# Latency trims in the Mamba-2 block's first group, the state update's hand-off from Pool to PE, and the order of vector work in the attention output blocks

A Trainium2 kernel in raw Bass, reviewed for correctness before it was run.

## The reference

~~~python
import math
import jax
import jax.numpy as jnp
from jax import lax
import numpy as np
D_MODEL = 2048
BATCH = 1
SEQ = 256
DEPTH = 2
N_A = DEPTH // 2
N_B = DEPTH - N_A
EXPAND = 2
D_INNER = EXPAND * D_MODEL
SSM_HEAD_DIM = 64
N_SSM_HEADS = D_INNER // SSM_HEAD_DIM
D_STATE = 128
N_GROUPS = 8
HEADS_PER_GROUP = N_SSM_HEADS // N_GROUPS
CONV_W = 4
CONV_DIM = D_INNER + 2 * N_GROUPS * D_STATE
IN_DIM = D_INNER + CONV_DIM + N_SSM_HEADS
CHUNK = 128
DIFF_HEAD_DIM = 64
N_DIFF_HEADS = D_MODEL // (2 * DIFF_HEAD_DIM)
Q_BLOCK = 128
NUM_BUCKETS = 32
MAX_DISTANCE = 128
D_FF = 4 * D_MODEL
NORM_EPS = 1e-6
kernel_name = "yoco_mamba2_diffattn_block"
def rms_norm(x, w, eps=NORM_EPS):
    xf = x.astype(jnp.float32)
    y = xf * lax.rsqrt(jnp.mean(xf * xf, axis=-1, keepdims=True) + eps)
    return (y * w.astype(jnp.float32)).astype(x.dtype)
def sq_relu_mlp(u, w1, w2):
    return jnp.square(jax.nn.relu(u @ w1)) @ w2
def causal_depthwise_conv(x, w, b):
    out = lax.conv_general_dilated(
        x, w[:, None, :], window_strides=(1,), padding=[(CONV_W - 1, 0)],
        dimension_numbers=("NWC", "WIO", "NWC"), feature_group_count=x.shape[-1])
    return out + b
def ssd_chunked_scan(xs, dt, A, Bm, Cm):
    bsz, L = xs.shape[0], xs.shape[1]
    nc = L // CHUNK
    def to_chunks(t):
        return jnp.moveaxis(t.reshape((bsz, nc, CHUNK) + t.shape[2:]), 1, 0)
    causal = jnp.tril(jnp.ones((CHUNK, CHUNK), dtype=bool))[None, :, :, None, None]
    def step(state, inp):
        x, d, b, c = inp
        a = d * A
        cum = jnp.cumsum(a, axis=1)
        seg = cum[:, :, None] - cum[:, None, :]
        decay = jnp.where(causal, jnp.exp(jnp.where(causal, seg, 0.0)), 0.0)
        cb = jnp.einsum("bign,bjgn->bijg", c, b)
        y_intra = jnp.einsum("bijg,bijgr,bjgr,bjgrp->bigrp", cb, decay, d, x)
        y_inter = jnp.einsum("bign,bgrpn,bigr->bigrp", c, state, jnp.exp(cum))
        to_end = jnp.exp(cum[:, -1:] - cum) * d
        new_state = (state * jnp.exp(cum[:, -1])[..., None, None]
                     + jnp.einsum("bjgn,bjgr,bjgrp->bgrpn", b, to_end, x))
        return new_state, y_intra + y_inter
    state0 = jnp.zeros((bsz, N_GROUPS, HEADS_PER_GROUP, SSM_HEAD_DIM, D_STATE), jnp.float32)
    _, ys = lax.scan(step, state0, (to_chunks(xs), to_chunks(dt), to_chunks(Bm), to_chunks(Cm)))
    return jnp.moveaxis(ys, 0, 1).reshape(xs.shape)
def mamba2_mixer(u, in_proj, conv_w, conv_b, dt_bias, A_log, D_skip, gate_norm_w, out_proj):
    bsz, L, _ = u.shape
    zxbcdt = u @ in_proj
    z = zxbcdt[..., :D_INNER]
    xbc = zxbcdt[..., D_INNER:D_INNER + CONV_DIM]
    dt_raw = zxbcdt[..., D_INNER + CONV_DIM:]
    xbc = jax.nn.silu(causal_depthwise_conv(xbc, conv_w, conv_b))
    xs = xbc[..., :D_INNER].astype(jnp.float32).reshape(bsz, L, N_GROUPS, HEADS_PER_GROUP, SSM_HEAD_DIM)
    Bm = xbc[..., D_INNER:D_INNER + N_GROUPS * D_STATE].astype(jnp.float32).reshape(bsz, L, N_GROUPS, D_STATE)
    Cm = xbc[..., D_INNER + N_GROUPS * D_STATE:].astype(jnp.float32).reshape(bsz, L, N_GROUPS, D_STATE)
    dt = jax.nn.softplus(dt_raw.astype(jnp.float32) + dt_bias.astype(jnp.float32))
    dt = dt.reshape(bsz, L, N_GROUPS, HEADS_PER_GROUP)
    A = -jnp.exp(A_log.astype(jnp.float32)).reshape(N_GROUPS, HEADS_PER_GROUP)
    y = ssd_chunked_scan(xs, dt, A, Bm, Cm)
    y = y + D_skip.astype(jnp.float32).reshape(N_GROUPS, HEADS_PER_GROUP)[:, :, None] * xs
    y = y.reshape(bsz, L, D_INNER)
    g = y * jax.nn.silu(z.astype(jnp.float32))
    g = g.reshape(bsz, L, N_GROUPS, D_INNER // N_GROUPS)
    g = g * lax.rsqrt(jnp.mean(g * g, axis=-1, keepdims=True) + 1e-5)
    g = g.reshape(bsz, L, D_INNER) * gate_norm_w.astype(jnp.float32)
    return g.astype(u.dtype) @ out_proj
def t5_causal_bucket(dist):
    n = jnp.maximum(dist, 0)
    max_exact = NUM_BUCKETS // 2
    nf = jnp.maximum(n, 1).astype(jnp.float32)
    large = max_exact + (jnp.log(nf / max_exact) / math.log(MAX_DISTANCE / max_exact)
                         * (NUM_BUCKETS - max_exact)).astype(jnp.int32)
    large = jnp.minimum(large, NUM_BUCKETS - 1)
    return jnp.where(n < max_exact, n, large)
def diff_attention(u, k, v, w_q, lq1, lk1, lq2, lk2, subln_w, out_proj, rel_bias, lambda_init):
    bsz, S, _ = u.shape
    q = (u @ w_q).reshape(bsz, S, N_DIFF_HEADS, 2, DIFF_HEAD_DIM)
    lam = (jnp.exp(jnp.sum(lq1.astype(jnp.float32) * lk1.astype(jnp.float32)))
           - jnp.exp(jnp.sum(lq2.astype(jnp.float32) * lk2.astype(jnp.float32)))
           + lambda_init)
    scale = DIFF_HEAD_DIM ** -0.5
    kpos = jnp.arange(S, dtype=jnp.int32)
    def block(i):
        start = i * Q_BLOCK
        qb = lax.dynamic_slice_in_dim(q, start, Q_BLOCK, axis=1)
        logits = jnp.einsum("bqhcd,bkhcd->bhcqk", qb, k).astype(jnp.float32) * scale
        qpos = start + jnp.arange(Q_BLOCK, dtype=jnp.int32)
        dist = qpos[:, None] - kpos[None, :]
        bias = jnp.transpose(rel_bias[t5_causal_bucket(dist)], (2, 0, 1))
        logits = logits + bias.astype(jnp.float32)[None, :, None]
        logits = jnp.where((dist >= 0)[None, None, None], logits, -jnp.inf)
        p = jax.nn.softmax(logits, axis=-1)
        attn = p[:, :, 0] - lam * p[:, :, 1]
        return jnp.einsum("bhqk,bkhe->bqhe", attn.astype(v.dtype), v)
    o = lax.map(block, jnp.arange(S // Q_BLOCK))
    o = jnp.moveaxis(o, 0, 1).reshape(bsz, S, N_DIFF_HEADS, 2 * DIFF_HEAD_DIM)
    o = rms_norm(o, subln_w, eps=1e-5) * (1.0 - lambda_init)
    return o.reshape(bsz, S, D_MODEL) @ out_proj
def setup_inputs(seed: int = 0) -> dict:
    key = jax.random.key(seed)
    ks = jax.random.split(key, 32)
    f32 = jnp.float32
    def nrm(k, shape, fan_in):
        return jax.random.normal(k, shape, f32) * (fan_in ** -0.5)
    def gain(k, shape):
        return 1.0 + 0.05 * jax.random.normal(k, shape, f32)
    x = jax.random.normal(ks[0], (BATCH, SEQ, D_MODEL), f32)
    a_in_proj = nrm(ks[1], (N_A, D_MODEL, IN_DIM), D_MODEL)
    a_conv_w = nrm(ks[2], (N_A, CONV_W, CONV_DIM), CONV_W)
    a_conv_b = 0.01 * jax.random.normal(ks[3], (N_A, CONV_DIM), f32)
    dt0 = jnp.exp(jax.random.uniform(ks[4], (N_A, N_SSM_HEADS), f32, math.log(1e-3), math.log(1e-1)))
    a_dt_bias = dt0 + jnp.log(-jnp.expm1(-dt0))
    a_A_log = jnp.log(jax.random.uniform(ks[5], (N_A, N_SSM_HEADS), f32, 1.0, 16.0))
    a_D = gain(ks[6], (N_A, N_SSM_HEADS))
    a_gate_norm_w = gain(ks[7], (N_A, D_INNER))
    a_out_proj = nrm(ks[8], (N_A, D_INNER, D_MODEL), D_INNER)
    kv_norm_w = gain(ks[9], (D_MODEL,))
    w_k = nrm(ks[10], (D_MODEL, N_DIFF_HEADS * 2 * DIFF_HEAD_DIM), D_MODEL)
    w_v = nrm(ks[11], (D_MODEL, N_DIFF_HEADS * 2 * DIFF_HEAD_DIM), D_MODEL)
    rel_bias = 0.5 * jax.random.normal(ks[12], (NUM_BUCKETS, N_DIFF_HEADS), f32)
    b_w_q = nrm(ks[13], (N_B, D_MODEL, N_DIFF_HEADS * 2 * DIFF_HEAD_DIM), D_MODEL)
    b_lambda_q1 = 0.1 * jax.random.normal(ks[14], (N_B, DIFF_HEAD_DIM), f32)
    b_lambda_k1 = 0.1 * jax.random.normal(ks[15], (N_B, DIFF_HEAD_DIM), f32)
    b_lambda_q2 = 0.1 * jax.random.normal(ks[16], (N_B, DIFF_HEAD_DIM), f32)
    b_lambda_k2 = 0.1 * jax.random.normal(ks[17], (N_B, DIFF_HEAD_DIM), f32)
    b_subln_w = gain(ks[18], (N_B, 2 * DIFF_HEAD_DIM))
    b_out_proj = nrm(ks[19], (N_B, D_MODEL, D_MODEL), D_MODEL)
    norm_pre_mix = gain(ks[20], (DEPTH, D_MODEL))
    norm_post_mix = gain(ks[21], (DEPTH, D_MODEL))
    norm_pre_mlp = gain(ks[22], (DEPTH, D_MODEL))
    norm_post_mlp = gain(ks[23], (DEPTH, D_MODEL))
    mlp_w1 = nrm(ks[24], (DEPTH, D_MODEL, D_FF), D_MODEL)
    mlp_w2 = nrm(ks[25], (DEPTH, D_FF, D_MODEL), D_FF)
    return {
        "x": x,
        "a_in_proj": a_in_proj, "a_conv_w": a_conv_w, "a_conv_b": a_conv_b,
        "a_dt_bias": a_dt_bias, "a_A_log": a_A_log, "a_D": a_D,
        "a_gate_norm_w": a_gate_norm_w, "a_out_proj": a_out_proj,
        "kv_norm_w": kv_norm_w, "w_k": w_k, "w_v": w_v, "rel_bias": rel_bias,
        "b_w_q": b_w_q, "b_lambda_q1": b_lambda_q1, "b_lambda_k1": b_lambda_k1,
        "b_lambda_q2": b_lambda_q2, "b_lambda_k2": b_lambda_k2,
        "b_subln_w": b_subln_w, "b_out_proj": b_out_proj,
        "norm_pre_mix": norm_pre_mix, "norm_post_mix": norm_post_mix,
        "norm_pre_mlp": norm_pre_mlp, "norm_post_mlp": norm_post_mlp,
        "mlp_w1": mlp_w1, "mlp_w2": mlp_w2,
    }
def reference(x, a_in_proj, a_conv_w, a_conv_b, a_dt_bias, a_A_log, a_D, a_gate_norm_w, a_out_proj,
              kv_norm_w, w_k, w_v, rel_bias,
              b_w_q, b_lambda_q1, b_lambda_k1, b_lambda_q2, b_lambda_k2, b_subln_w, b_out_proj,
              norm_pre_mix, norm_post_mix, norm_pre_mlp, norm_post_mlp, mlp_w1, mlp_w2):
    bsz, S, _ = x.shape
    h = x
    k_shared = None
    v_shared = None
    for l in range(DEPTH):
        u = rms_norm(h, norm_pre_mix[l])
        if l < N_A:
            mix = mamba2_mixer(u, a_in_proj[l], a_conv_w[l], a_conv_b[l], a_dt_bias[l], a_A_log[l],
                               a_D[l], a_gate_norm_w[l], a_out_proj[l])
        else:
            if l == N_A:
                kv_in = rms_norm(h, kv_norm_w)
                k_shared = (kv_in @ w_k).reshape(bsz, S, N_DIFF_HEADS, 2, DIFF_HEAD_DIM)
                v_shared = (kv_in @ w_v).reshape(bsz, S, N_DIFF_HEADS, 2 * DIFF_HEAD_DIM)
            j = l - N_A
            lambda_init = 0.8 - 0.6 * math.exp(-0.3 * l)
            mix = diff_attention(u, k_shared, v_shared, b_w_q[j], b_lambda_q1[j], b_lambda_k1[j],
                                 b_lambda_q2[j], b_lambda_k2[j], b_subln_w[j], b_out_proj[j],
                                 rel_bias, lambda_init)
        h = h + rms_norm(mix, norm_post_mix[l])
        m = sq_relu_mlp(rms_norm(h, norm_pre_mlp[l]), mlp_w1[l], mlp_w2[l])
        h = h + rms_norm(m, norm_post_mlp[l])
    return h
_drawn_inputs = setup_inputs
def setup_inputs(seed=0):
    import zlib
    import numpy as np
    out = dict(_drawn_inputs(seed))
    spreads = {}
    factors = {'a_conv_b': 4.878, 'b_lambda_q1': 200.0, 'b_lambda_q2': 4.089}
    for name, (base, spread) in spreads.items():
        noise = np.random.default_rng([zlib.crc32(name.encode()), seed]).standard_normal(out[name].shape)
        drawn = base * np.exp(spread * noise) if base else spread * noise
        out[name] = jnp.asarray(drawn.astype(out[name].dtype))
    for name, factor in factors.items():
        out[name] = (out[name] * factor).astype(out[name].dtype)
    return out
~~~

## The kernel before

This version passed the check below.

Parts that the change does not touch are left out, as marked.

~~~python
from contextlib import ExitStack
import numpy as np
import concourse.bass as bass
from concourse import mybir
F32 = mybir.dt.float32
F32R = mybir.dt.float32r
I32 = mybir.dt.int32
BF16 = mybir.dt.bfloat16
ALU = mybir.AluOpType
ACT = mybir.ActivationFunctionType
AX = mybir.AxisListType.X
P = 128
D = 2048
S = 256
MT = S // P
DI = 2 * D
G = 8
R = 8
PD = 64
NS = 128
NH = G * R
TAPS = 4
# ... lines 23 to 26 left out
HEADS = 16
HG = 4
QG = HEADS // HG
DH = 64
FF = 4 * D
BLK = 512
KT = D // P
NT = D // BLK
PIECES = 4
BUCKETS = 32
MAX_DISTANCE = 128
LAMBDA_INIT = 0.8 - 0.6 * float(np.exp(-0.3))
MASKED = -1.0e30
LEAD = 4
SLAB = 1024
SMALL_LOADS = 9
RING = 4
UNIT = 512
X_PHASE, KV_PHASE, B_PHASE = 32, 32, (0, 0)
SLOT = SLAB + UNIT // 4
SHIFT = {"v": KV_PHASE // 4}
MLP_TURNS = ((4, 7), (5, 5), (6, 6), (7, 7), (4, 4), (5, 5), (6, 6), (7, 7))
TURN_BANKS = (((3, 3), (4, 4), (5, 5), (6, 6), (2, 2), (7, 7), (3, 3), (4, 4)), MLP_TURNS,
              ((5, 7), (6, 6), (2, 2), (7, 7), (5, 5), (6, 6), (2, 2), (7, 7)), MLP_TURNS)
SPREAD_BANK = (None, 6, 2, 6)
AWAKE_BANK = 2
END_BANKS = (1, 2, 3, 4)
X_PIECES = ((0, 256), (256, 512), (512, 1024), (1024, 1536), (1536, 2048))
X_PIECE = (0, 1, 2, 2, 3, 3, 4, 4)
H_PIECES = ((0, 128), (128, 256), (256, 512), (512, 1024), (1024, 1536), (1536, 2048))
H_PIECE = ((0, 1), (2, 2), (3, 3), (3, 3), (4, 4), (4, 4), (5, 5), (5, 5))
LAST_PARTS = ((0, 0, 512), (1, 0, 256), (1, 256, 512))
AWAKE, FIRST_AWAKE = 30, (10, 13, 8)
H_STEPS = MT * len(H_PIECES)
Y_SUMS = MT * NT + 1
SEED_BITS, SEED_SLOPE, SEED_PLUS = 0x5F1FFFF9, 0.703952253, 2.38924456
CUBIC = 0.375 ** 0.5
def bucket_bounds():
    exact = BUCKETS // 2
    n = np.arange(S)
    large = exact + (np.log(np.maximum(n, 1).astype(np.float32) / exact)
                     / np.float32(np.log(MAX_DISTANCE / exact)) * (BUCKETS - exact)).astype(np.int32)
    bucket = np.where(n < exact, n, np.minimum(large, BUCKETS - 1))
    return [int(np.argmax(bucket >= b)) for b in range(BUCKETS)] + [S]
class Plan:
# ... lines 72 to 75 left out
USUAL_PLAN = Plan((-7, -4, 0, 2), (-5, -2, 4, 6), (3, 5, 7, 9), (5, 7, 9, 11), (7, 9, 11, 13),
                  5, 6, (7, 2, 7, 2))
LAST_PLAN = Plan((-7, -4, 0, 2), (-5, -2, 4, 6), (3, 5, 7, 9), (5, 7, 9, 11), (7, 9, 11, 13),
# ... lines 79 to 129 left out
def build(nc, w, out):
# ... lines 131 to 138 left out
    MIX_FIRST = units(("xs", 5)) + units(("dt", 1)) + units(("xs", 8))[5:] + units(("bc", 4), ("z", 8))
    FIRST_TURNS = {0: (0, 1), 1: (2, 3), 2: (4,), 3: (5,), 4: (6, 7)}
    MIX_BODY = units(("xs", 8), ("bc", 4), ("acc", 8), ("z", 8))
    MIX_LAST = units(("xs", 8), ("bc", 4), ("z", 8), ("acc", 8))
    ACC = units(("acc", 8))
    MLP_FIRST = [(u, i) for i in range(3) for u in ("up", "next")] + units(("up", 8))[3:] + units(("next", 8))[3:]
    MLP_BODY = units(("acc0", 8), ("up0", 8), ("acc1", 8), ("up1", 8))
    MLP_LAST = units(("acc0", 8), ("acc1", 8))
    UP_BLOCK = {"up": 0, "next": 1, "up0": 2, "up1": 3}
    RS_SPREAD, RS_USED = ("next", 3), ("next", 4)
    MLP_X_TURNS = {("up", 0): 1, ("next", 0): 2, ("next", 1): 3, ("up", 2): 4, ("next", 2): 5, ("up", 3): 6, ("up", 4): 7}
    ATT_XK = {("q", 0): 1, ("q", 1): 2, ("q", 2): 3, ("q", 3): 4, ("q", 4): 5, ("q", 5): 6, ("q", 6): 7}
    ATT_X_TURNS = {("q", 0): 1, ("k", 0): 2, ("k", 1): 3, ("k", 2): 4, ("k", 3): 5, ("k", 4): 6, ("k", 5): 7}
    QKV = (("q", 8), ("k", 8), ("v", 8))
    QK_TURNED = [(u, i) for i in range(8) for u in ("q", "k")]
    ATT = (QK_TURNED + units(("v", 8)), units(*QKV, ("out0", 8)), units(*QKV), units(*QKV, ("out1", 8), ("out2", 8)))
    ATT_STARTS = tuple(sum(len(order) for order in ATT[:g]) for g in range(QG + 1))
    OUT_BLOCK = {"out0": 0, "out1": 1, "out2": 2}
    ADDED_BLOCKS = (0, 0, 1, 1)
    SPREAD = {True: ("z", 3), False: ("acc", 7)}
    STATE = {True: ("z", 6), False: ("z", 3)}
    SILU_BC = {True: ("z", 0), False: ("acc", 0)}
    UP_BANKS = ((0, 1), (2, 3))
    OUT_BANKS, MLP_OUT_BANKS, MIX_OUT_BANKS, MIX_LAST_BANKS = (3, 5, 3, 5), (4, 6, 4, 6), (3, 5, 0, 5), (0, 3, 5, 0)
    BANKS_OF = {mix: MIX_OUT_BANKS, mlp0: MLP_OUT_BANKS, att: OUT_BANKS, mlp1: MLP_OUT_BANKS}
    LAST_BANKS = {mix: (5, 6, 7), mlp0: (6, 7, 0), att: (5, 6, 7), mlp1: (6, 7, 0)}
    DECAY = {True: ("z", 4), False: ("acc", 3)}
    INTRA = {True: ("z", 4), False: ("acc", 7)}
    ctx = ExitStack()
    with ctx:
        def sb(name, shape, dt=F32, stack=ctx):
            return stack.enter_context(nc.sbuf_tensor(name, shape, dt))
        rooms = {}
        def halves(name, shape, phase, stack=ctx):
            n = shape[1] * shape[2]
            room = stack.enter_context(nc.sbuf_tensor(name, [P, 2 * n + phase // 4], F32R, align_bytes=UNIT))
# ... lines 175 to 179 left out
        def sem(name):
            return ctx.enter_context(nc.semaphore(name))
# ... lines 182 to 205 left out
        ps = ctx.enter_context(nc.psum_tensor("ps", [P, 8, BLK], F32))
# ... lines 207 to 220 left out
        cumb_room = mem.enter_context(nc.sbuf_tensor("cumb", [P, 2 * 4 * S], F32R, align_bytes=UNIT))
# ... lines 222 to 263 left out
        cum_dram = nc.dram_tensor("cum_scratch", [NH, S], F32, kind="Internal").ap()
        bias_dram = nc.dram_tensor("bias_scratch", [HEADS, P + S], F32, kind="Internal").ap()
        raw_in = [sem(f"raw_in{i}") for i in range(RING)]
        hi_ready, lo_ready, slab_used = sem("hi_ready"), sem("lo_ready"), sem("slab_used")
        consts_ready, small_in, norm_in = sem("consts_ready"), sem("small_in"), sem("norm_in")
        x_in = [sem(f"x_in{n}") for n in range(PIECES)]
        x_scaled = [sem(f"x_scaled{n}") for n in range(len(X_PIECES))]
        heads_in, rel_in, lam_in = sem("heads_in"), sem("rel_in"), sem("lam_in")
        par_t, par_ready = sem("par_t"), sem("par_ready")
        postw_in, cum_out, cumb_in, bias_out, tab_in = (
            sem("postw_in"), sem("cum_out"), sem("cumb_in"), sem("bias_out"), sem("tab_in"))
        y_zeroed, acc_added, part_done, part_added = sem("y_zeroed"), sem("acc_added"), sem("part_done"), sem("part_added")
        xt_first, x_first_hi, x_first_lo = sem("xt_first"), sem("x_first_hi"), sem("x_first_lo")
        y_sq, yw_ready, h_new, h_sq, rms_ready = sem("y_sq"), sem("yw_ready"), sem("h_new"), sem("h_sq"), sem("rms_ready")
        rows_cleared, summed, rooted = sem("rows_cleared"), sem("summed"), sem("rooted")
        xt_done, x_hi, x_lo = sem("xt_done"), sem("x_hi"), sem("x_lo")
        b_hi, h_ready, u_ready, u_low = sem("b_hi"), sem("h_ready"), sem("u_ready"), sem("u_low")
        xk_hi, xk_lo, rs_spread, rs_row_ready = sem("xk_hi"), sem("xk_lo"), sem("rs_spread"), sem("rs_row_ready")
        dve_chain, act_chain, pool_chain = sem("dve_chain"), sem("act_chain"), sem("pool_chain")
        dt_rows = sem("dt_rows")
        dt_done, dt_v, dt_e, dt_l, da_ready, cum_done, cum_ready = (
            sem("dt_done"), sem("dt_v"), sem("dt_e"), sem("dt_l"), sem("da_ready"), sem("cum_done"), sem("cum_ready"))
        cumt_done, cumt_ready, expd_ready = sem("cumt_done"), sem("cumt_ready"), sem("expd_ready")
        cpar_ready, gcum_ready = sem("cpar_ready"), sem("gcum_ready")
        pre_ready, conv_done, silu_done = sem("pre_ready"), sem("conv_done"), sem("silu_done")
        seg_done, decay_done = sem("seg_done"), sem("decay_done")
        spread_done, xs_ready, pool_ready, cb_ready, mt_ready = (
            sem("spread_done"), sem("xs_ready"), sem("pool_ready"), sem("cb_ready"), sem("mt_ready"))
        state_done, state_ready, y_done, zs_ready = (
            sem("state_done"), sem("state_ready"), sem("y_done"), sem("zs_ready"))
# ... lines 294 to 387 left out
        def _(pool):
# ... lines 389 to 423 left out
            def sum_squares(g):
                pool.wait_ge(g_sq, g)
                chain.mark(g_.tensor_tensor(out=zs[:, 0:2, :], in0=zs[:, 0:2, :], in1=zs[:, 2:4, :], op=ALU.add))
                chain.wait()
                g_.tensor_tensor(out=zs[:, 0, :], in0=zs[:, 0, :], in1=zs[:, 1, :], op=ALU.add).then_inc(g_added, 1)
            def group(g):
                if above(g):
# ... lines 431 to 450 left out
                if above(g):
                    pool.wait_ge(h_ready, g)
                chain.mark(g_.tensor_copy(gpar[:, :], par[:, bass.ds(80 + g * 4, 4)]))
                for c in range(MT):
                    last = g_.tensor_tensor(
                        out=xd[:, c, :].rearrange("p (r d) -> p r d", r=R), in0=xs[:, c, :].rearrange("p (r d) -> p r d", r=R),
                        in1=column_bcast(dt[:, c, bass.ds(g * R, R)], PD), op=ALU.mult)
                    chain.mark(last)
                    if c == 0:
                        chain.wait()
                        g_.tensor_tensor(out=xe[:, :].rearrange("p (r d) -> p r d", r=R),
                                         in0=xd[:, 0, :].rearrange("p (r d) -> p r d", r=R),
                                         in1=column_bcast(todend[:, bass.ds(g * R, R)], PD),
                                         op=ALU.mult)
                g_.tensor_tensor(out=yg[:, :, :], in0=conv[:, 0:4, :], in1=column_bcast(dcol[:, bass.ds(g * 4, 4)], S),
                                 op=ALU.mult).then_inc(pool_ready, 1)
            pool.wait_ge(par_ready, 2)
            group(0)
            pool.dma_start(postw[:, :], w["norm_post_mix"][0].partition_broadcast(P)).then_inc(postw_in, 16)
            zero_y(0)
            with pool.Fori(0, G - 1) as t:
                chain.enter(t, 4)
                group(t + 1)
            chain.leave(G - 1, 4)
            sum_squares(G)
            next_postw(1, w["norm_post_mlp"][0])
# ... lines 477 to 492 left out
        def _(act):
            chain = Tally(act, act_chain)
            sc = nc.scalar
            def split(s, lo=0):
                act.wait_ge(raw_in[s.raw], s.arrived)
                if above(s.n, LEAD - 1):
                    act.wait_ge(slab_used, s.n - LEAD + 1)
                sc.activation(whi[:, s.split, lo:lo + SLAB], raw[:, s.raw, :], ACT.Copy).then_inc(hi_ready, 1)
            def square_sum(slot, src, dst, done):
                sc.activation(junk[:, slot, 0:src.shape[-1]], src, ACT.Square, accum_out=dst).then_inc(done, 1)
# ... lines 503 to 528 left out
            def spread_rs(r):
                act.wait_ge(rs_spread, r)
                sc.activation(rs_row[:, :], ps[:, SPREAD_BANK[r], 0:S], ACT.Copy).then_inc(rs_row_ready, 1)
            def output_norm(ph, r, i):
                added = NT * (ph.block0 + ph.blocks - 1)
# ... lines 534 to 561 left out
            for p in range(PIECES):
# ... lines 563 to 565 left out
                for t in range(MT):
                    square_sum(MT * (p % 2) + t, h[:, t, piece(p)], ssh[:, t, p:p + 1], h_sq)
            act.wait_ge(par_t, 1)
            sc.activation(par[:, 0:32], ps[:, 2, 0:32], ACT.Copy).then_inc(par_ready, 1)
            take_root(sum_h, 1)
            act.wait_ge(par_ready, 1)
            def scale_x(n):
                lo, hi = X_PIECES[n]
                act.wait_ge(x_scaled[0], MT)
                for t in range(MT):
                    sc.activation(y[:, t, lo:hi], h[:, t, lo:hi], ACT.Copy, scale=rsh[:, t:t + 1]).then_inc(x_scaled[n], 1)
            split(mix.slab(0))
            scale_x(1)
            x_halves(0, (0,), 0)
            split(mix.slab(1))
            x_halves(0, (1,), 0)
            for k in (2, 3):
                scale_x(k)
                split(mix.slab(k))
                x_halves(0, (k,), 0)
            scale_x(4)
            def first_step(unit, i):
                if unit == "xs" and i < 2:
                    x_halves(0, (4 + i,), 0)
                if (unit, i) == ("xs", 2):
                    x_halves(0, (6, 7), 0)
                if (unit, i) == ("xs", 5):
                    act.wait_ge(dt_v, 1)
                    sc.activation(tmp[:, 1, :, :], tmp[:, 0, :, :], ACT.Exp, scale=-1.0)
                    sc.activation(hd[:, 1, :], hd[:, 1, :], ACT.Exp).then_inc(dt_e, 1)
                    act.wait_ge(dt_l, 1)
                    sc.activation(tmp[:, 3, :, :], tmp[:, 2, :, :], ACT.Ln).then_inc(dt_e, 1)
                if (unit, i) == ("xs", 6):
                    act.wait_ge(par_t, 2)
                    sc.activation(par[:, 32:], ps[:, 2, 32:], ACT.Copy).then_inc(par_ready, 1)
                    act.wait_ge(par_ready, 2)
                    sc.mul(subw[:, :], par[:, 112:113], 1.0 - LAMBDA_INIT).then_inc(subw_ready, 1)
                if (unit, i) == ("bc", 1):
                    act.wait_ge(cum_ready, 1)
                    sc.activation(todend[:, :], todend[:, :], ACT.Exp).then_inc(expd_ready, 1)
                    act.wait_ge(lam_ready, 1)
                    sc.activation(neglam[:, 2:4], neglam[:, 0:2], ACT.Exp).then_inc(lam_e, 1)
            def mix_step(first, g, unit, i):
                z_first = first or is_last(g, G)
                group = g + 1 if unit == "acc" else g
                last_group = is_last(g, G)
                if first:
                    first_step(unit, i)
                if ((unit, i) == ("xs", 1) and not first) or ((unit, i) == ("acc", 1) and last_group):
                    act.wait_ge(gated, group)
                    sc.activation(zs[:, :, :], yg[:, :, :], ACT.Square).then_inc(g_sq, 1)
                if ((unit, i) == ("xs", 2) and not first) or ((unit, i) == ("acc", 2) and last_group):
                    block_hi(last_b[0] if unit == "acc" else bhi[0])
                if (unit, i) == ("xs", 7):
                    if not first:
                        act.wait_ge(silu_done, 2 * g)
                    for b in range(2):
                        sc.activation(pre[:, 2 * b:2 * b + 2, TAPS - 1:], ps[:, b, :].rearrange("p (f s) -> p f s", f=2),
                                      ACT.Copy).then_inc(pre_ready, 1)
                if (unit, i) == ("bc", 3):
                    sc.activation(pre[:, 4:6, TAPS - 1:], ps[:, 2, :].rearrange("p (f s) -> p f s", f=2),
                                  ACT.Copy).then_inc(pre_ready, 1)
                    act.wait_ge(conv_done, 2 * g + 1)
                    for f in range(4):
# ... lines 630 to 649 left out
                if (unit, i) == STATE[z_first]:
                    act.wait_ge(state_done, g + 1)
                    sc.activation(state[:, :], ps[:, 7, :], ACT.Copy).then_inc(state_ready, 1)
                if (unit, i) == ("z", 7):
                    sc.activation(zs[:, :, :].rearrange("p (b f) s -> p b (f s)", b=2), ps[:, 3:5, :], ACT.Silu).then_inc(zs_ready, 1)
# ... lines 655 to 675 left out
            def mlp(ph, r, col):
                x_first(r, col)
                h_squares(r, 0)
                def low_sums(unit, i, s, b):
                    if i == 7 and unit in UP_BLOCK:
                        act.wait_ge(slab_used, s.used)
                        act.wait_ge(h_ready, ph.features(b + UP_BLOCK[unit] - 1))
                        sc.activation(relu[:, :, :].rearrange("p n (f s) -> p (n f) s", f=2), ps[:, 0:4, S:],
                                      ACT.Copy).then_inc(u_low, 1)
                def up(which, b):
                    act.wait_ge(u_ready, 2 * (8 * (r - 1) + b + 1))
# ... lines 687 to 708 left out
            def attend(j, p, plan=USUAL_PLAN):
                for i in range(HG):
# ... lines 711 to 719 left out
                    if j == plan.turn_weights[i]:
                        act.wait_ge(at_t, n + 1)
                        sc.activation(att_t[:, :], ps[:, plan.weights_bank, 0:S + P], ACT.Copy).then_inc(at_copied, 1)
                    if j == plan.out[i]:
                        act.wait_ge(o_done, n + 1)
                        for c in range(MT):
                            square_sum(c, ps[:, plan.out_bank, c * P:(c + 1) * P], ssa[:, i, c:c + 1], o_sq)
                    if j == plan.turn_out[i]:
                        act.wait_ge(ot_done, n + 1)
                        sc.activation(att_b[p][0][:, i, :], ps[:, plan.turned_banks[i], 0:S], ACT.Copy, scale=subw[:, :]).then_inc(b_hi, 1)
            def att_step(first, g, unit, i):
                if first and (unit, i) == ("q", 7):
# ... lines 732 to 738 left out
                if (unit, i) == ("k", 7 if first else 0):
                    sc.activation(qt[:, :, :].rearrange("p f s -> p (f s)"), ps[:, 0:2, :].rearrange("p b n -> p (b n)"),
                                  ACT.Copy).then_inc(q_copied, 1)
                if unit in "qk" and not first:
                    attend(i + 8 * (unit == "k"), g - 1)
# ... lines 744 to 758 left out
            for nt in range(NT):
                act.wait_ge(end_done, nt + 1)
                sc.activation(h[:, 1, nt * BLK:(nt + 1) * BLK], ps[:, END_BANKS[nt], :], ACT.Copy).then_inc(end_copied, 1)
        @block.vector
        def _(dve):
            chain = Tally(dve, dve_chain)
            ve = nc.vector
            def split(s, lo=0):
                dve.wait_ge(hi_ready, s.n + 1)
                ve.tensor_tensor(out=wlo[:, s.split, lo:lo + SLAB], in0=raw[:, s.raw, :],
                                 in1=whi[:, s.split, lo:lo + SLAB].bitcast(F32),
                                 op=ALU.subtract).then_inc(lo_ready, 1)
            def link(ins):
                chain.mark(ins)
                chain.wait()
# ... lines 774 to 809 left out
            def steps(ph, first_k, order, body, t=0, per=0, urgent=False, early=None, late=None):
                for k, (unit, i) in enumerate(order):
# ... lines 812 to 833 left out
                    body(unit, i)
            def add_output(ph, b, i, banks=OUT_BANKS):
                if i % 2 == 0:
                    return
# ... lines 838 to 840 left out
                if ph is mix:
# ... lines 842 to 845 left out
                    return
                ve.tensor_tensor(out=cols, in0=cols, in1=ps[:, bank:bank + 2, :], op=ALU.add).then_inc(acc_added, 1)
            def inverse_rms_of_h(r):
                dve.wait_ge(h_sq, MT * PIECES * (r + 1))
# ... lines 850 to 894 left out
            def residual(r, n):
                lo, hi = H_PIECES[n]
                dve.wait_ge(yw_ready, NT * r + lo // BLK + 1)
                for t in range(MT):
                    ve.scalar_tensor_tensor(out=h[:, t, lo:hi], in0=y[:, t, lo:hi], scalar=rsy[:, t:t + 1],
                                            in1=h[:, t, lo:hi], op0=ALU.mult, op1=ALU.add).then_inc(h_new, 1)
            def y_factor(r, nt):
                weigh_y(r, nt, (0,))
# ... lines 903 to 926 left out
            def last_norm(r):
                y_factor(r, 3)
                ve.tensor_scalar(diag[:, 1, :], ident[:, :], rsy[:, 1:2], None, ALU.mult).then_inc(end_diag, 1)
                for nt in range(NT):
# ... lines 931 to 933 left out
                    ve.scalar_tensor_tensor(out=h[:, 0, cols], in0=y[:, 0, cols], scalar=rsy[:, 0:1], in1=h[:, 0, cols],
                                            op0=ALU.mult, op1=ALU.add).then_inc(end_h, 1)
            def block_lo(hi, lo):
                for f in range(4):
# ... lines 938 to 951 left out
            for t in range(MT):
                lo, hi = X_PIECES[0]
                ve.tensor_scalar(y[:, t, lo:hi], h[:, t, lo:hi], rsh[:, t:t + 1], None, ALU.mult).then_inc(x_scaled[0], 1)
            dve.wait_ge(par_ready, 1)
            for k in range(LEAD):
                split(mix.slab(k))
                x_halves(0, (k,), 0)
            def lambdas():
                dve.wait_ge(lam_in, 64)
                for i in range(2):
                    link(ve.tensor_tensor(out=lamv[:, 2 * i, :], in0=lamv[:, 2 * i, :], in1=lamv[:, 2 * i + 1, :], op=ALU.mult))
                    last = ve.reduce_sum(neglam[:, i:i + 1], lamv[:, 2 * i, :], AX)
                last.then_inc(lam_ready, 1)
            def time_steps():
                dve.wait_ge(heads_in, 48)
                dve.wait_ge(dt_done, 1)
                link(ve.tensor_tensor(out=dt[:, :, :], in0=ps[:, 7, 0:2 * NH].rearrange("p (c n) -> p c n", c=MT),
                                      in1=hd[:, 0, :].unsqueeze(1).to_broadcast([P, MT, NH]), op=ALU.add))
                link(ve.tensor_scalar(tmp[:, 0, :, :], dt[:, :, :], -1.0, None, ALU.mult))
                ve.tensor_tensor(out=tmp[:, 0, :, :], in0=tmp[:, 0, :, :], in1=dt[:, :, :], op=ALU.max).then_inc(dt_v, 1)
                link(ve.tensor_scalar(dt[:, :, :], dt[:, :, :], 0.0, None, ALU.max))
                for half in range(2):
                    rows = slice(half * PD, (half + 1) * PD)
                    ve.tensor_copy(dcol[rows, :], hd[rows, 2, half::2])
                dve.wait_ge(dt_e, 1)
                ve.tensor_scalar(tmp[:, 2, :, :], tmp[:, 1, :, :], 1.0, None, ALU.add).then_inc(dt_l, 1)
                dve.wait_ge(dt_l, 1)
                link(ve.tensor_scalar(tmp[:, 0, :, :], tmp[:, 2, :, :], 1.0, None, ALU.is_equal))
                dve.wait_ge(dt_e, 2)
                link(ve.scalar_tensor_tensor(out=tmp[:, 2, :, :], in0=tmp[:, 2, :, :], scalar=-1.0,
                                             in1=tmp[:, 0, :, :], op0=ALU.add, op1=ALU.add))
                link(ve.tensor_tensor(out=tmp[:, 3, :, :], in0=tmp[:, 3, :, :], in1=tmp[:, 0, :, :], op=ALU.add))
                link(ve.reciprocal(tmp[:, 2, :, :], tmp[:, 2, :, :]))
                link(ve.tensor_tensor(out=tmp[:, 3, :, :], in0=tmp[:, 3, :, :], in1=tmp[:, 1, :, :], op=ALU.mult))
                link(ve.tensor_tensor(out=tmp[:, 3, :, :], in0=tmp[:, 3, :, :], in1=tmp[:, 2, :, :], op=ALU.mult))
                link(ve.tensor_tensor(out=dt[:, :, :], in0=dt[:, :, :], in1=tmp[:, 3, :, :], op=ALU.add))
                ve.scalar_tensor_tensor(out=da[:, :, :], in0=dt[:, :, :], scalar=-1.0,
                                        in1=hd[:, 1, :].unsqueeze(1).to_broadcast([P, MT, NH]),
                                        op0=ALU.mult, op1=ALU.mult).then_inc(da_ready, 1)
            def dt_out(unit, i):
                if unit == "dt":
                    dve.wait_ge(slab_used, mix.slab(5).used)
                    ve.tensor_copy(cumt[:, :], ps[0:NH, 7, 0:S]).then_inc(dt_rows, 1)
            def first_step(unit, i):
                if unit == "xs" and i < 2:
                    x_halves(0, (4 + i,), 0)
                if (unit, i) == ("xs", 2):
                    x_halves(0, (6, 7), 0)
                if (unit, i) == ("xs", 5):
                    time_steps()
                if (unit, i) == ("bc", 0):
# ... lines 1003 to 1017 left out
            def convolve(first, g, unit):
                lo, hi = (0, 4) if unit == "xs" else (4, 6)
                dve.wait_ge(cpar_ready, g + 1)
                dve.wait_ge(pre_ready, 3 * g + (2 if unit == "xs" else 3))
                if not first:
                    dve.wait_ge(spread_done, 2 * g)
# ... lines 1024 to 1026 left out
                for tap in range(1, TAPS):
                    for f in range(lo, hi):
                        chain.wait(back=hi - lo - 1)
                        ins = ve.scalar_tensor_tensor(
                            out=conv[:, f, :], in0=pre[:, f, tap:tap + S], scalar=cpar[:, tap, f:f + 1],
                            in1=conv[:, f, :], op0=ALU.mult, op1=ALU.add)
                        if (tap, f) == (TAPS - 1, hi - 1):
                            ins.then_inc(conv_done, 1)
                        else:
                            chain.mark(ins)
            def mix_step(first, g, unit, i):
                z_first = first or is_last(g, G)
                if first:
                    first_step(unit, i)
                group = g + 1 if unit == "acc" else g
                if ((unit, i) == ("xs", 3) and not first) or ((unit, i) == ("acc", 3) and is_last(g, G)):
                    dve.wait_ge(b_hi, group)
                    block_lo(*((last_b if unit == "acc" else (bhi[0], blo[0]))))
                if (unit, i) == ("xs", 6) and not first:
                    gate_factor(g)
                if (unit, i) == (("z", 1) if z_first else ("xs", 4)):
                    dve.wait_ge(cumb_in, 16 * (g + 1))
                    dve.wait_ge(gcum_ready, g + 1)
                    if not first:
                        dve.wait_ge(y_done, g)
                    for c in range(MT):
                        for r in range(R):
                            last = ve.tensor_scalar(m[:, c, r, :], cumb[:, r, c * P:(c + 1) * P], gcum[:, c, r:r + 1], 0.0,
                                                    ALU.subtract, ALU.min)
                    last.then_inc(seg_done, 1)
                if (unit, i) in (("xs", 7), ("bc", 3)) and not (first and unit == "xs"):
                    convolve(first, g, unit)
                if unit == "acc":
                    add_output(mix, g - 1, i, MIX_LAST_BANKS if is_last(g, G) else MIX_OUT_BANKS)
                if (unit, i) == SPREAD[z_first]:
                    dve.wait_ge(spread_done, 2 * g + 2)
                    ve.tensor_copy(bt[:, :], ps[:, 2, 0:P])
# ... lines 1064 to 1073 left out
                if (unit, i) == ("z", 7):
                    dve.wait_ge(y_done, g + 1)
                    dve.wait_ge(pool_ready, g + 1)
                    dve.wait_ge(ecb_ready, g + 1)
                    by_bank = yg[:, :, :].rearrange("p (b f) s -> p b (f s)", b=2)
# ... lines 1079 to 1159 left out
            def attend(j, p, plan=USUAL_PLAN):
                for i in range(HG):
# ... lines 1162 to 1197 left out
                    if j == plan.turn_out[i]:
                        dve.wait_ge(b_hi, att.ready0 + n + 1)
                        ve.scalar_tensor_tensor(out=att_b[p][1][:, i, :], in0=ps[:, plan.turned_banks[i], 0:S], scalar=subw[:, :],
                                                in1=att_b[p][0][:, i, :].bitcast(F32), op0=ALU.mult, op1=ALU.subtract)\
                            .then_inc(h_ready, 1)
            def att_step(first, g, unit, i):
# ... lines 1204 to 1214 left out
                if first and (unit, i) == ("q", 4):
                    inverse_rms_of_h(2)
                    diagonal(rsh, rms_ready)
                    link(ve.tensor_scalar(rs_q[:, :], rsh, DH ** -0.5, None, ALU.mult))
                if unit in "qk" and not first:
                    attend(i + 8 * (unit == "k"), g - 1)
                if (unit, i) == ("k", 7):
                    if first:
                        dve.wait_ge(rs_row_ready, 2)
                    ve.tensor_tensor(out=kt_[:, :, :], in0=ps[:, 3:5, :].rearrange("p b (f s) -> p (b f) s", f=2),
                                     in1=rs_row[:, :].unsqueeze(1).to_broadcast([P, HG, S]), op=ALU.mult).then_inc(k_copied, 1)
                if unit == "v":
                    attend(i - 8, g)
                if unit in OUT_BLOCK:
                    if (unit, i) == ("out0", 0):
                        dve.wait_ge(y_zeroed, 3)
                    add_output(att, OUT_BLOCK[unit], i)
                    if is_last(g):
                        attend(i + 8 * (unit == "out2"), g, LAST_PLAN)
            dve.wait_ge(subw_ready, 1)
            for g in range(QG):
                steps(att, ATT_STARTS[g], ATT[g], lambda u, i: att_step(g == 0, g, u, i))
            steps(att, ATT_STARTS[QG], ACC, lambda u, i: last_output(att, 2, i), urgent=True,
                  early=lambda u, i: weigh_first(2, i), late=lambda: weigh_y(2, 1))
            boundary(2, mlp1, 48)
            mlp(mlp1, 3, 48)
            last_norm(3)
        @block.tensor
        def _(pe):
            te = nc.tensor
            def three(outs, lhs, rhs, start, stop):
                (lh, ll), (rh, rl) = lhs, rhs
# ... lines 1247 to 1346 left out
            def first_slab(r, s):
# ... lines 1348 to 1362 left out
                last.then_inc(slab_used, 1)
            def keep_awake(times=AWAKE, bank=AWAKE_BANK):
                for n in range(times):
                    te.transpose(ps[:, bank, (n % 4) * P:(n % 4 + 1) * P], ident[:, :], ident[:, :])
# ... lines 1367 to 1374 left out
            pe.wait_ge(norm_in, 16)
            te.transpose(ps[:, 2, 0:32], par_rows[0:32, 0, :], ident[0:32, 0:32]).then_inc(par_t, 1)
            for n in range(2):
                pe.wait_ge(h_sq, MT * (PIECES - 2 + n))
                keep_awake(FIRST_AWAKE[n], 0)
            def turn_rows():
                pe.wait_ge(small_in, 16 * SMALL_LOADS)
                for i in range(4):
                    last = te.transpose(ps[:, 2, i * P:(i + 1) * P], par_rows[:, i, :], ident[:, :])
                last.then_inc(par_t, 1)
            def spread(g):
                pe.wait_ge(silu_done, 2 * g + 2)
# ... lines 1387 to 1396 left out
            def mix_step(first, g, unit, i, s):
# ... lines 1398 to 1402 left out
                if unit == "bc":
                    if i == 0 and first:
                        pe.wait_ge(par_ready, 2)
                    if i == 0 and not first:
                        pe.wait_ge(gated, g)
# ... lines 1408 to 1428 left out
                if (unit, i) == ("acc", 5) and last_group:
                    sum_squares(G)
                if first and (unit, i) == ("xs", 5):
                    turn_dt()
                    turn_rows()
                if first and (unit, i) == ("bc", 0):
                    decays()
                if first and (unit, i) == ("bc", 1):
                    pe.wait_ge(cum_ready, 1)
                    for c in range(MT):
                        last = te.transpose(ps[0:NH, 7, c * P:(c + 1) * P], cum[:, c, :], ident[:, :])
                    last.then_inc(cumt_done, 1)
                if (unit, i) == SPREAD[z_first]:
                    if not z_first:
                        pe.wait_ge(acc_added, 4 * (g - 1) + 3)
                    spread(g)
                if (unit, i) == STATE[z_first]:
                    pe.wait_ge(cb_ready, g + 1)
                    pe.wait_ge(pool_ready, g + 1)
                    if not first:
                        pe.wait_ge(sums_read, g)
                    te.matmul(ps[:, 7, :], bt[:, :], xe[:, :], start=True, stop=True).then_inc(state_done, 1)
                if (unit, i) == ("z", 7):
                    if first:
                        keep_awake(8)
                    if not first:
                        pe.wait_ge(acc_added, 4 * added)
                    for c in range(MT):
                        pe.wait_ge(mt_ready, 2 * g + c + 1)
                        for r in range(R):
                            col = (r // 2 % 2) * S + c * P
                            te.matmul(ps[r % 2 * PD:(r % 2 + 1) * PD, 5 + r // 4, col:col + P], xd[:, c, r * PD:(r + 1) * PD],
                                      m[:, c, r, :], start=True, stop=True, skip_group_check=True)
                    pe.wait_ge(state_ready, g + 1)
                    for f in range(4):
                        last = te.matmul(ps[:, 2, f * P:(f + 1) * P], state[:, f * P:(f + 1) * P], conv[:, 5, P:],
                                         start=True, stop=True, skip_group_check=True)
                    last.then_inc(y_done, 1)
            def decays():
                pe.wait_ge(da_ready, 1)
                for c in range(MT):
                    te.matmul(ps[:, 7, c * NH:(c + 1) * NH], causal[:, :], da[:, c, :], start=True, stop=True,
                              skip_group_check=True)
                te.matmul(ps[:, 7, 2 * NH:3 * NH], ones[:, :], da[:, 0, :], start=True, stop=True,
# ... lines 1473 to 1532 left out
            def attend(j, p, plan=USUAL_PLAN):
                for i in range(HG):
# ... lines 1535 to 1555 left out
                    if j == plan.turn_out[i]:
                        pe.wait_ge(o_ready, MT * (n + 1))
                        pe.wait_ge(lg_ready, HG * (p + 1))
                        if i >= 2 and plan is USUAL_PLAN:
                            pe.wait_ge(h_ready, att.ready0 + n - 1)
                        for c in range(MT):
                            last = te.transpose(ps[:, plan.turned_banks[i], c * P:(c + 1) * P], ob[:, i, c, :], ident[:, :])
# ... lines 1563 to 1570 left out
            def att_step(first, g, unit, i, s):
# ... lines 1572 to 1575 left out
                if unit == "v":
# ... lines 1577 to 1579 left out
                    if i == 1:
                        pe.wait_ge(q_copied, g + 1)
                        pe.wait_ge(k_copied, g + 1)
                        if not first:
                            pe.wait_ge(h_ready, att.features(g - 1))
                    attend(i - 8, g)
                if unit in OUT_BLOCK:
# ... lines 1587 to 1591 left out
                if unit in "qk" and not first:
                    if (unit, i) == ("q", 0):
                        pe.wait_ge(v_copied, g)
                    if (unit, i) == ("q", 3):
                        pe.wait_ge(acc_added, NT * (att.block0 + ADDED_BLOCKS[g]))
                    attend(i + 8 * (unit == "k"), g - 1)
            for k, (unit, i) in enumerate(ATT[0]):
# ... lines 1599 to 1625 left out
INPUTS = ["x", "a_in_proj", "a_conv_w", "a_conv_b", "a_dt_bias", "a_A_log", "a_D", "a_gate_norm_w", "a_out_proj",
# ... lines 1627 to 1629 left out
def kernel(**inputs):
# ... lines 1631 to 1634 left out
    for name in INPUTS:
        arrays[name] = np.ascontiguousarray(inputs[name])
        aps[name] = nc.dram_tensor(name, arrays[name].shape, mybir.dt.from_np(arrays[name].dtype),
                                   kind="ExternalInput").ap()
    out = nc.dram_tensor("out", (1, S, D), F32, kind="ExternalOutput").ap()
# ... lines 1640 to 1642 left out
~~~

## The change

The change shortens waits on the critical path. The state matmul starts as soon as `xe` exists, through a new semaphore `xe_ready`, instead of waiting for all of Pool's group work. The softplus correction computes its reciprocal factor in `da` while ACT is still taking the logarithm, the parameter copy on ACT moves ahead of the time-step activations, and the first group's segment differences start one unit earlier. In the last attention group the vector engine serves attention before adding the output block, and some PE filler transposes are dropped.

~~~diff
--- before.py
+++ after.py
@@ -55,9 +55,9 @@
 X_PIECE = (0, 1, 2, 2, 3, 3, 4, 4)
 H_PIECES = ((0, 128), (128, 256), (256, 512), (512, 1024), (1024, 1536), (1536, 2048))
 H_PIECE = ((0, 1), (2, 2), (3, 3), (3, 3), (4, 4), (4, 4), (5, 5), (5, 5))
 LAST_PARTS = ((0, 0, 512), (1, 0, 256), (1, 256, 512))
-AWAKE, FIRST_AWAKE = 30, (10, 13, 8)
+AWAKE, FIRST_AWAKE = 24, (10, 13, 8)
 H_STEPS = MT * len(H_PIECES)
 Y_SUMS = MT * NT + 1
 SEED_BITS, SEED_SLOPE, SEED_PLUS = 0x5F1FFFF9, 0.703952253, 2.38924456
 CUBIC = 0.375 ** 0.5
@@ -274,8 +274,9 @@
             sem("postw_in"), sem("cum_out"), sem("cumb_in"), sem("bias_out"), sem("tab_in"))
         y_zeroed, acc_added, part_done, part_added = sem("y_zeroed"), sem("acc_added"), sem("part_done"), sem("part_added")
         xt_first, x_first_hi, x_first_lo = sem("xt_first"), sem("x_first_hi"), sem("x_first_lo")
         y_sq, yw_ready, h_new, h_sq, rms_ready = sem("y_sq"), sem("yw_ready"), sem("h_new"), sem("h_sq"), sem("rms_ready")
+        xe_ready = sem("xe_ready")
         rows_cleared, summed, rooted = sem("rows_cleared"), sem("summed"), sem("rooted")
         xt_done, x_hi, x_lo = sem("xt_done"), sem("x_hi"), sem("x_lo")
         b_hi, h_ready, u_ready, u_low = sem("b_hi"), sem("h_ready"), sem("u_ready"), sem("u_low")
         xk_hi, xk_lo, rs_spread, rs_row_ready = sem("xk_hi"), sem("xk_lo"), sem("rs_spread"), sem("rs_row_ready")
@@ -460,9 +461,9 @@
                         chain.wait()
                         g_.tensor_tensor(out=xe[:, :].rearrange("p (r d) -> p r d", r=R),
                                          in0=xd[:, 0, :].rearrange("p (r d) -> p r d", r=R),
                                          in1=column_bcast(todend[:, bass.ds(g * R, R)], PD),
-                                         op=ALU.mult)
+                                         op=ALU.mult).then_inc(xe_ready, 1)
                 g_.tensor_tensor(out=yg[:, :, :], in0=conv[:, 0:4, :], in1=column_bcast(dcol[:, bass.ds(g * 4, 4)], S),
                                  op=ALU.mult).then_inc(pool_ready, 1)
             pool.wait_ge(par_ready, 2)
             group(0)
@@ -589,16 +590,16 @@
                     x_halves(0, (4 + i,), 0)
                 if (unit, i) == ("xs", 2):
                     x_halves(0, (6, 7), 0)
                 if (unit, i) == ("xs", 5):
+                    act.wait_ge(par_t, 2)
+                    sc.activation(par[:, 32:], ps[:, 2, 32:], ACT.Copy).then_inc(par_ready, 1)
                     act.wait_ge(dt_v, 1)
                     sc.activation(tmp[:, 1, :, :], tmp[:, 0, :, :], ACT.Exp, scale=-1.0)
                     sc.activation(hd[:, 1, :], hd[:, 1, :], ACT.Exp).then_inc(dt_e, 1)
                     act.wait_ge(dt_l, 1)
                     sc.activation(tmp[:, 3, :, :], tmp[:, 2, :, :], ACT.Ln).then_inc(dt_e, 1)
                 if (unit, i) == ("xs", 6):
-                    act.wait_ge(par_t, 2)
-                    sc.activation(par[:, 32:], ps[:, 2, 32:], ACT.Copy).then_inc(par_ready, 1)
                     act.wait_ge(par_ready, 2)
                     sc.mul(subw[:, :], par[:, 112:113], 1.0 - LAMBDA_INIT).then_inc(subw_ready, 1)
                 if (unit, i) == ("bc", 1):
                     act.wait_ge(cum_ready, 1)
@@ -976,15 +977,15 @@
                 dve.wait_ge(dt_e, 1)
                 ve.tensor_scalar(tmp[:, 2, :, :], tmp[:, 1, :, :], 1.0, None, ALU.add).then_inc(dt_l, 1)
                 dve.wait_ge(dt_l, 1)
                 link(ve.tensor_scalar(tmp[:, 0, :, :], tmp[:, 2, :, :], 1.0, None, ALU.is_equal))
+                link(ve.scalar_tensor_tensor(out=da[:, :, :], in0=tmp[:, 2, :, :], scalar=-1.0,
+                                             in1=tmp[:, 0, :, :], op0=ALU.add, op1=ALU.add))
+                link(ve.reciprocal(da[:, :, :], da[:, :, :]))
+                link(ve.tensor_tensor(out=da[:, :, :], in0=da[:, :, :], in1=tmp[:, 1, :, :], op=ALU.mult))
                 dve.wait_ge(dt_e, 2)
-                link(ve.scalar_tensor_tensor(out=tmp[:, 2, :, :], in0=tmp[:, 2, :, :], scalar=-1.0,
-                                             in1=tmp[:, 0, :, :], op0=ALU.add, op1=ALU.add))
                 link(ve.tensor_tensor(out=tmp[:, 3, :, :], in0=tmp[:, 3, :, :], in1=tmp[:, 0, :, :], op=ALU.add))
-                link(ve.reciprocal(tmp[:, 2, :, :], tmp[:, 2, :, :]))
-                link(ve.tensor_tensor(out=tmp[:, 3, :, :], in0=tmp[:, 3, :, :], in1=tmp[:, 1, :, :], op=ALU.mult))
-                link(ve.tensor_tensor(out=tmp[:, 3, :, :], in0=tmp[:, 3, :, :], in1=tmp[:, 2, :, :], op=ALU.mult))
+                link(ve.tensor_tensor(out=tmp[:, 3, :, :], in0=tmp[:, 3, :, :], in1=da[:, :, :], op=ALU.mult))
                 link(ve.tensor_tensor(out=dt[:, :, :], in0=dt[:, :, :], in1=tmp[:, 3, :, :], op=ALU.add))
                 ve.scalar_tensor_tensor(out=da[:, :, :], in0=dt[:, :, :], scalar=-1.0,
                                         in1=hd[:, 1, :].unsqueeze(1).to_broadcast([P, MT, NH]),
                                         op0=ALU.mult, op1=ALU.mult).then_inc(da_ready, 1)
@@ -1043,9 +1044,9 @@
                     dve.wait_ge(b_hi, group)
                     block_lo(*((last_b if unit == "acc" else (bhi[0], blo[0]))))
                 if (unit, i) == ("xs", 6) and not first:
                     gate_factor(g)
-                if (unit, i) == (("z", 1) if z_first else ("xs", 4)):
+                if (unit, i) == (("z", 0) if first else ("z", 1) if z_first else ("xs", 4)):
                     dve.wait_ge(cumb_in, 16 * (g + 1))
                     dve.wait_ge(gcum_ready, g + 1)
                     if not first:
                         dve.wait_ge(y_done, g)
@@ -1227,11 +1228,11 @@
                     attend(i - 8, g)
                 if unit in OUT_BLOCK:
                     if (unit, i) == ("out0", 0):
                         dve.wait_ge(y_zeroed, 3)
-                    add_output(att, OUT_BLOCK[unit], i)
                     if is_last(g):
                         attend(i + 8 * (unit == "out2"), g, LAST_PLAN)
+                    add_output(att, OUT_BLOCK[unit], i)
             dve.wait_ge(subw_ready, 1)
             for g in range(QG):
                 steps(att, ATT_STARTS[g], ATT[g], lambda u, i: att_step(g == 0, g, u, i))
             steps(att, ATT_STARTS[QG], ACC, lambda u, i: last_output(att, 2, i), urgent=True,
@@ -1443,15 +1444,13 @@
                         pe.wait_ge(acc_added, 4 * (g - 1) + 3)
                     spread(g)
                 if (unit, i) == STATE[z_first]:
                     pe.wait_ge(cb_ready, g + 1)
-                    pe.wait_ge(pool_ready, g + 1)
+                    pe.wait_ge(xe_ready, g + 1)
                     if not first:
                         pe.wait_ge(sums_read, g)
                     te.matmul(ps[:, 7, :], bt[:, :], xe[:, :], start=True, stop=True).then_inc(state_done, 1)
                 if (unit, i) == ("z", 7):
-                    if first:
-                        keep_awake(8)
                     if not first:
                         pe.wait_ge(acc_added, 4 * added)
                     for c in range(MT):
                         pe.wait_ge(mt_ready, 2 * g + c + 1)
~~~

## The check

The check is the build for the chip, then a run in the instruction-level simulator with its race detector on. The run must end, and the outputs must be finite and agree with the reference within bounds. The ways it can end:

A. it passes
B. a data race: two accesses to the same memory (SBUF, PSUM or DRAM) that nothing orders, a PSUM bank conflict among them
C. a semaphore race: a wait that different increments can meet, or an increment or clear that is not ordered with a wait and can change what the wait sees
D. deadlock or hang: instructions wait on each other for ever, whether the build finds the cycle, the simulator stops, or the run times out
E. NaN or inf turns up in an output or on the way
F. wrong values: finite, but they differ from the reference by more than the check allows
G. a read of memory that was never written or still holds another tile's data, or an access out of bounds
H. the build refuses the kernel: no space, an operand or instruction that the hardware rules do not allow, or a check of the builder such as low-precision accumulation
I. the chip stops the program with an error

## The review, before the run

**State hand-off (Pool to PE), riskiest.** In `group(g)` Pool issues `xd[:, 0]`, a chain wait, `xe` (now `.then_inc(xe_ready, 1)`), `xd[:, 1]`, then `yg` with `.then_inc(pool_ready, 1)`. PE used to run `pe.wait_ge(pool_ready, g + 1)` at `STATE`. That wait protected `xe`, and it also protected both halves of `xd`, which PE reads later at `("z", 7)`.

The new wait, `pe.wait_ge(xe_ready, g + 1)`, is enough for the state matmul itself, whose Pool operand is `xe`. The chain wait before `xe` means it also covers `xd[:, 0]`. Pool issues `xd[:, 1]` after the instruction that carries the increment, so nothing in `xe_ready` covers it.

At `("z", 7)` PE loops over `c` and reads `xd[:, c, r * PD:(r + 1) * PD]` after `pe.wait_ge(mt_ready, 2 * g + c + 1)`.
- `mt_ready` reports the masked decay `m`, which appears to be vector-engine work built from `decay_done` and `cb`. Neither needs `xd`.
- DVE's visible `dve.wait_ge(pool_ready, g + 1)` sits at its own `("z", 7)`, after `y_done`, which is too late to help.
- `state_ready` is waited on after the `c` loop and derives only from `state_done`.
- `acc_added` is skipped in the first group. Later it concerns earlier output blocks.
- The other Pool semaphore that follows `xd[:, 1]`, `pool_chain`, is Pool's own.

So for `c = 1` no visible edge joins Pool's write to PE's read, in any of the eight groups. By time the write probably lands first: 512 two-input elements take about 1.1 us on Pool, and a unit or more separates `STATE` from `z 7`. A race detector works on ordering, so that does not help. Only a wait in an omitted line could close this.

**Other effects of the lost wait.** Pool waits for `xs_ready` before `xe`, so the PSUM banks holding the spread of `xs` still look released through `xe_ready`. `conv` and `yg` are covered by DVE's `pool_ready` wait. `xe_ready` gets one increment per group, eight in all, against waits for `g + 1`.

**`time_steps`.** The new order computes `u / ((w - 1) + eq)` in `da`, then multiplies by `ln(w) + eq`. This is the same product with one reassociation. DVE does not write `tmp[:, 2]` while ACT may read it for `Ln`, so starting before `dt_e` 2 is legal. Each step is linked: seven links before, seven after. `da` is rewritten before `da_ready`, and PE reads it only after that.

**ACT parameter copy.** PE runs `turn_dt()` then `turn_rows()` at `("xs", 5)`, so `par_t` 2 follows directly. It does not depend on the `dt_v` wait now behind it, so there is no cycle. PE still waits on `par_ready` 2 before `bc` work reuses bank 2.

**Segment step at `("z", 0)`.** It still waits on `cumb_in` and `gcum_ready`. DVE stalls one unit earlier. The cumulative sums are transposed at `("bc", 1)`, and slabs are split `LEAD` ahead. A hang would need the broadcast load to sit behind a slab that DVE has not released, which is unlikely.

**`add_output` after `attend`.** Output banks alternate `(3, 5, 3, 5)` per pair of units. The add at unit 1 is needed when bank 3 is reused at unit 4. DVE's attention at unit `j` needs PE work of about the same unit, so some two units of slack remain. Increment counts are unchanged.

**`keep_awake`.** Fewer or no filler transposes changes no data. The y matmuls into bank 2 use `start=True`.

**Least trusted place:** PE's read of `xd[:, 1]` at `("z", 7)`.

A 0.15, B 0.74, C 0.01, D 0.04, E 0.01, F 0.01, G 0.02, H 0.01, I 0.01

Forecast: B

## The result

The version failed with a data race.

~~~text
RaceCondition: Single-core race (core 0)
READ(xd) without proper synchronization with prior op WRITE(xd) which is Pool instruction #75, but this READ is only synchronized with Pool instructions through #74.
Prior Instruction I-1138 :  PL TensorTensor out=[dt.float32@xd_set+512:[[1024, 128], [1, 512]]] in=[dt.float32@xs_set+512:[[1024, 128], [1, 512]], dt.float32@dt_set+64:[[128, 128], [1, 8], [0, 64]]] op=AluOpType.mult  update:S[pool_chain]++1
Current Instruction I-7597 :  PE Matmult wait:S[mt_ready]>=2 out=[dt.float32@ps_set+2688:[[4096, 64], [1, 128]]] in=[dt.float32@m_set+1024:[[2048, 128], [1, 128]], dt.float32@xd_set+512:[[1024, 128], [1, 64]]] start_tensor_calc=True stop_tensor_calc=True tile_size=(128, 64) tile_position=(0, 0) 
~~~

## The repair

A later version passed the same check. Against the failing version:

~~~diff
--- before.py
+++ after.py
@@ -1446,18 +1446,19 @@
                 if (unit, i) == STATE[z_first]:
                     pe.wait_ge(cb_ready, g + 1)
                     pe.wait_ge(xe_ready, g + 1)
                     if not first:
                         pe.wait_ge(sums_read, g)
                     te.matmul(ps[:, 7, :], bt[:, :], xe[:, :], start=True, stop=True).then_inc(state_done, 1)
                 if (unit, i) == ("z", 7):
                     if not first:
                         pe.wait_ge(acc_added, 4 * added)
+                    pe.wait_ge(pool_ready, g + 1)
                     for c in range(MT):
                         pe.wait_ge(mt_ready, 2 * g + c + 1)
                         for r in range(R):
                             col = (r // 2 % 2) * S + c * P
                             te.matmul(ps[r % 2 * PD:(r % 2 + 1) * PD, 5 + r // 4, col:col + P], xd[:, c, r * PD:(r + 1) * PD],
                                       m[:, c, r, :], start=True, stop=True, skip_group_check=True)
                     pe.wait_ge(state_ready, g + 1)
                     for f in range(4):
                         last = te.matmul(ps[:, 2, f * P:(f + 1) * P], state[:, f * P:(f + 1) * P], conv[:, 5, P:],
~~~

## Why

**The fault.** In Pool's `group(g)` the tail runs in this order:
1. `xd[:, 0, :]` is written.
2. `chain.wait()` runs.
3. `xe` is written, now with `.then_inc(xe_ready, 1)`.
4. `xd[:, 1, :]` is written, from the second pass of `for c in range(MT)`.
5. `yg` is written with `.then_inc(pool_ready, 1)`.

Before the change, PE waited with `pe.wait_ge(pool_ready, g + 1)` at `STATE[z_first]`. That increment belongs to step 5, so the wait covered `xe` and both halves of `xd`. PE is one in-order stream, so the wait also covered PE's later reads of `xd` at `("z", 7)`. The change replaced it with `pe.wait_ge(xe_ready, g + 1)`. That increment belongs to step 3, so it covers `xe` and `xd[:, 0]` but not step 4.

**The message, counted out.**
- The write has output `xd_set+512`, and its second input is `dt_set+64` with `[1, 8], [0, 64]`. `dt` holds `NH` = 64 columns per `c`, so offset 64 is `c` = 1 with `g * R` = 0. This is `group(0)`, second half.
- The read waits `mt_ready>=2`. With `2 * g + c + 1`, `g` = 0 and `c` = 1 give 2.
- Its output `ps_set+2688` is 5·512 + 128: bank 5, `col` = `c * P` = 128, `r` = 0. Its inputs `m_set+1024` and `xd_set+512` agree.

The write is Pool instruction #75, and PE is known to be ordered after Pool only through #74. In code order the Pool instruction just before `xd[:, 1]` is the `xe` product, so #74 fits `xe`. The message does not name it.

The write itself updates only `pool_chain`. The reading matmul carries `mt_ready>=2` and is still ordered only through #74, so `mt_ready` brings no later Pool instruction with it. `acc_added` is skipped in the first group. `state_ready` is waited on only after the `c` loop.

For the first group `STATE[True]` is `("z", 6)`, one unit before the reads. The removed `keep_awake(8)` stood between the two and took time, but its printed lines raise no semaphore and wait on none, so it would not have ordered Pool's write.

**The repair.** It is one line: `pe.wait_ge(pool_ready, g + 1)` at `("z", 7)`, before the `c` loop. Pool raises `pool_ready` on the `yg` instruction, after `xd[:, 1]`, once per group, so the wait for `g + 1` is exact in every trip. This is a real cure: it restores the missing edge just before the loop that reads the data. The state matmul keeps its early start on `xe_ready`.

All other parts of the change stay as they were in the version that passed: the `da` reordering, the parameter copy, the earlier segment step, the later `add_output` and the dropped fillers. None of them caused this failure.

**Not settled.** The report shows group 0 only. Later groups use the same body, but `added` and the setting of `mt_ready` are in omitted lines, so whether another edge orders them is not shown. Nothing shows whether the read would actually have come before the write on a chip.

## On a chip

It could do harm: the Trainium skill's architecture overview says the engines run in parallel and that unsynchronised access to the same memory is a real hazard, so PE could multiply with old contents of `xd[:, 1]` and give wrong outputs with no error. Pool can also be held up while a vector instruction has the shared SBUF port pair (the SBUF page), so its write has no fixed deadline. No chip run is shown, and the usual timing may well let the write land first.

## The review in hindsight

The review named the cause and the right letter. The deciding step was to list everything the old wait had protected, and not only the operand of the matmul beneath it: "it also protected both halves of `xd`, which PE reads later at `("z", 7)`." It then placed `xd[:, 1]` after the instruction that raises `xe_ready`, and went through `mt_ready`, `state_ready`, `acc_added` and `pool_chain` as possible substitutes.

Its reading of `mt_ready` was an inference. The report bears out, for group 0, that `mt_ready` does not order the write of `xd[:, 1]`, since the matmul that waits for `mt_ready>=2` is the one accused.

One weak spot is the estimate that "By time the write probably lands first". On the write's side it counts only Pool's own 1.1 us and leaves out that Pool can be blocked by a vector instruction on the shared port pair. The review rightly gave this no weight in the forecast.

## What to carry to other kernels

When a wait is narrowed to an earlier increment, list every later read and write that the old wait also covered, on the same engine and on engines ordered through it, not just the instruction that follows it. An increment says nothing about instructions issued after the one that raises it; check where each buffer half is written relative to that instruction, especially inside a short unrolled loop. If one reader can start early and another needs the rest, keep both waits, each placed before its own reader. A gap in time or filler work between a producer on one engine and a consumer on another orders nothing.
